# A change to a kernel

A Trainium2 kernel in Tile. Each change is traced through the code before it is run; then its result is given, and at the end why.

## The inputs

From the reference program:

~~~python
D_MODEL = 1024
BATCH = 1
SEQ = 256
DEPTH = 2
CTX_LEN = 256
GRID_W = 64
N_MIXERS = 4
N_MOD = 9
D_FF = 2816
EPS = 1e-6
NEG = -1e30
NA_HEADS = 16
NA_HD = D_MODEL // NA_HEADS
NA_WIN_R = 8
NA_WIN_C = 16
NA_QBLK_C = 16
NA_KBLK_C = NA_QBLK_C + NA_WIN_C
ML_HEADS = 4
ML_HD = D_MODEL // ML_HEADS
ML_CONV = 3
ML_CHUNK = 64
DA_HEADS = 8
DA_HD = D_MODEL // DA_HEADS // 2
DA_QBLK = 128
ROPE_BASE = 10000.0
GLA_HEADS = 4
GLA_DK = D_MODEL // 2 // GLA_HEADS
GLA_DV = D_MODEL // GLA_HEADS
GLA_RANK = 16
GLA_TAU = 16.0
GLA_CHUNK = 64
LAYERS_PER_MIXER = tuple((DEPTH - m + N_MIXERS - 1) // N_MIXERS for m in range(N_MIXERS))
kernel_name = 'hybrid_interleaved_diffusion_block'
_drawn_inputs = setup_inputs
def setup_inputs(seed: int = 0) -> dict:
    key = jax.random.key(seed)
    ks = jax.random.split(key, 32)
    D = D_MODEL
    n_na, n_ml, n_da, n_gla = LAYERS_PER_MIXER
    dk_t = GLA_HEADS * GLA_DK
    def nrm(i, shape, std):
        return std * jax.random.normal(ks[i], shape, jnp.float32)
    def gain(i, shape):
        return 1.0 + nrm(i, shape, 0.02)
    ig_b = nrm(14, (n_ml, 2, 1, ML_HEADS), 0.1)
    fg_b = jax.random.uniform(ks[15], (n_ml, 2, 1, ML_HEADS), jnp.float32, 3.0, 6.0)
    ml_gate_b = jnp.concatenate([ig_b, fg_b], axis=2).reshape(n_ml, 4 * ML_HEADS)
    return {
        'x': nrm(0, (BATCH, SEQ, D), 1.0),
        'c': nrm(1, (BATCH, D), 1.0),
        'ctx': nrm(2, (BATCH, CTX_LEN, D), 1.0),
        'c_ctx': nrm(3, (D,), 1.0),
        'ada_w': nrm(4, (DEPTH, D, N_MOD * D), 0.5 * D ** -0.5),
        'ada_b': nrm(5, (DEPTH, N_MOD * D), 0.01),
        'norm_g': gain(6, (DEPTH, 3, D)),
        'ffn_w13': nrm(7, (DEPTH, 2, D, 2 * D_FF), D ** -0.5),
        'ffn_w2': nrm(8, (DEPTH, 2, D_FF, D), D_FF ** -0.5),
        'final_g': gain(9, (D,)),
        'na_w_kvq': nrm(10, (n_na, D, 3 * D), D ** -0.5),
        'na_rpb': nrm(11, (n_na, NA_HEADS, 2 * NA_WIN_R - 1, 2 * NA_WIN_C - 1), 0.02),
        'na_w_o': nrm(12, (n_na, D, D), D ** -0.5),
        'ml_w_in': nrm(13, (n_ml, D, 4 * D + 4 * ML_HEADS), D ** -0.5),
        'ml_gate_b': ml_gate_b,
        'ml_conv_w': nrm(16, (n_ml, ML_CONV, 2 * D), ML_CONV ** -0.5),
        'ml_norm_g': gain(17, (n_ml, D)),
        'ml_w_o': nrm(18, (n_ml, D, D), D ** -0.5),
        'da_w_kvq': nrm(19, (n_da, D, 3 * D), D ** -0.5),
        'da_lam': nrm(20, (n_da, 4, DA_HD), 0.1),
        'da_norm_g': gain(21, (n_da, D)),
        'da_w_o': nrm(22, (n_da, D, D), D ** -0.5),
        'gla_w_in': nrm(23, (n_gla, D, 2 * dk_t + 2 * D + 2 * GLA_RANK), D ** -0.5),
        'gla_w_gate_up': nrm(24, (n_gla, 2, GLA_RANK, dk_t), GLA_RANK ** -0.5),
        'gla_b_gate': nrm(25, (n_gla, 2, dk_t), 0.1),
        'gla_norm_g': gain(26, (n_gla, D)),
        'gla_w_o': nrm(27, (n_gla, D, D), D ** -0.5),
    }
def setup_inputs(seed=0):
    import zlib
    import numpy as np
    out = dict(_drawn_inputs(seed))
    spreads = {}
    factors = {'ada_b': 4.582,
     'norm_g': 8.0,
     'final_g': 8.099,
     'na_rpb': 64.0,
     'ml_norm_g': 64.0,
     'ml_conv_w': 7.944}
    for name, (base, spread) in spreads.items():
        noise = np.random.default_rng([zlib.crc32(name.encode()), seed]).standard_normal(out[name].shape)
        drawn = base * np.exp(spread * noise) if base else spread * noise
        out[name] = __import__('jax').numpy.asarray(drawn.astype(out[name].dtype))
    for name, factor in factors.items():
        out[name] = (out[name] * factor).astype(out[name].dtype)
    return out
~~~

## The kernel

This version passes the check below. Parts that the changes do not touch are left out, as marked.

~~~python
from contextlib import ExitStack
import numpy as np
import concourse.bass as bass
import concourse.tile as tile
from concourse import mybir
from concourse.masks import make_identity
from concourse._compat import with_exitstack
F32 = mybir.dt.float32
F32R = mybir.dt.float32r
AF = mybir.ActivationFunctionType
ALU = mybir.AluOpType
AX = mybir.AxisListType
P = 128
D = 1024
KD = D // P
NL = 256
NT = 512
DFF = 2816
KF = DFF // P
GROUPS = ((0, 6), (6, 8), (14, 8))
EPS = 1e-6
NEG = -1e30
LAT, CTX = 0, 1
BOTH = (LAT, CTX)
NSPLIT = 4
ML_ORDER = "q0 q1 q2 o0 q3 o1 g k0 v0 k1 v1 k2 v2 k3 v3 o2 o3".split()
ML_NORM = "q1"
HALF = (slice(0, NL), slice(NL, NT))
@with_exitstack
def hybrid_block(ctx: ExitStack, tc: tile.TileContext, h_in, s_in, s_row, ada0, ada, ada_b, norm_g, final_g,
# ... lines 31 to 33 left out
    V, S, G, T = nc.vector, nc.scalar, nc.gpsimd, nc.tensor
    const = ctx.enter_context(tc.tile_pool(name="const", bufs=1))
    big = ctx.enter_context(tc.tile_pool(name="big", bufs=1))
    wp = ctx.enter_context(tc.tile_pool(name="wp", bufs=5))
    tmp = ctx.enter_context(tc.tile_pool(name="tmp", bufs=2))
    ps = ctx.enter_context(tc.tile_pool(name="ps", bufs=1, space=bass.MemoryType.PSUM))
    def acc(shape, name):
        return ps.tile(shape, F32, tag="acc", name=name, bufs=4)
    def ps_s(shape, name):
        return ps.tile(shape, F32, tag="s", name=name, bufs=2)
    def ps_t(shape, name):
        return ps.tile(shape, F32, tag="t", name=name, bufs=2)
    h = big.tile([P, KD, NT], F32, name="h")
    a_h = big.tile([P, KD, NT + 8], F32R, name="a_h")
    a_l = big.tile([P, KD, NT + 8], F32R, name="a_l")
    g_h = big.tile([P, KD, NT], F32R, name="g_h")
    g_l = big.tile([P, KD, NT], F32R, name="g_l")
    A = (a_h, a_l)
    GG = (g_h, g_l)
    sv = const.tile([P, KD, 32], F32, name="sv")
# ... lines 54 to 56 left out
    ab = const.tile([P, 2, 9, KD, 2], F32, name="ab")
    nc.scalar.dma_start(out=ab, in_=ada_b)
    ng = const.tile([P, 2, 3, KD, 2], F32, name="ng")
    nc.scalar.dma_start(out=ng, in_=norm_g)
    fg = const.tile([P, KD], F32, name="fg")
    nc.scalar.dma_start(out=fg, in_=final_g)
    S.activation(out=sv, in_=sv, func=AF.Silu)
    ident = const.tile([P, P], F32, name="ident")
    make_identity(nc, ident)
    ones = const.tile([P, P], F32, name="ones")
    V.memset(ones, 1.0)
    mhalf = const.tile([P, 2], F32, name="mhalf")
    V.memset(mhalf, -0.5)
    mod = [const.tile([P, 9, KD, 2], F32, name=f"mod{i}") for i in range(2)]
    gain = [const.tile([P, 3, KD, 2], F32, name=f"gain{i}") for i in range(2)]
    def quad_load(pool, q):
        us = []
        for kh in range(2):
            u = pool.tile([P, 4, 512], F32, tag="adaw", name=f"adaq{q}_{kh}", bufs=4)
            nc.sync.dma_start(out=u, in_=ada0[q, kh])
            us.append(u)
        return us
    def quad_sum(gt, kh, u):
        for kc in range(4):
            for j in range(4):
                MM(gt[32 * j:32 * j + 32, 0, :], sv[:, 4 * kh + kc, :], u[:, kc, j * P:(j + 1) * P],
                   start=(kh == 0 and kc == 0), stop=(kh == 1 and kc == 3))
    def quad_end(pool, gt, q):
        gs = pool.tile([P, P], F32, tag="gs", name=f"gs{q}", bufs=2)
        V.tensor_copy(out=gs, in_=gt[:, 0, :])
        T.transpose(out=gt[:, 1, :], in_=gs, identity=ident)
        k = slice(2 * q, 2 * q + 2)
        src = gt[:, 1, :].rearrange("p (k m c) -> p k m c", k=2, m=2)[:, :, :, 0:2]
        V.tensor_tensor(out=mod[0][:, 0:2, k, :].rearrange("p m k r -> p k m r"), in0=src,
                        in1=ab[:, 0, 0:2, k, :].rearrange("p m k r -> p k m r"), op=ALU.add)
        V.scalar_tensor_tensor(out=gain[0][:, 0, k, :], in0=mod[0][:, 1, k, :], scalar=1.0, in1=ng[:, 0, 0, k, :],
                               op0=ALU.add, op1=ALU.mult)
    def ada_items(pool, items, bufs):
        sb = pool.tile([P, 2, D], F32, name=f"sb_{items[0][0]}_{items[0][1]}", bufs=1)
        def first():
            nc.sync.dma_start(out=sb, in_=bass.AP(tensor=s_row.tensor, offset=s_row.offset, ap=[[0, P], [1, 2 * D]]))
            S.activation(out=sb, in_=sb, func=AF.Silu)
        def item(li, m, kp, nr):
            u = pool.tile([P, 2, D], F32, tag="adaw", name=f"ada{li}_{m}_{kp}", bufs=bufs)
            nc.sync.dma_start(out=u, in_=ada[li, m, kp])
            for j in range(2):
                for r in range(nr):
                    junk = pool.tile([P, D], F32, tag="junk", name=f"jk{li}_{m}_{kp}_{j}_{r}", bufs=1)
# ... lines 105 to 116 left out
    class Units:
        def __init__(self):
            self.todo, self.ready, self.at, self.raw = [], {}, 0, None
        def plan(self, key, src, n=1024, inner=P):
            self.todo.append((key, src, n, inner))
        def fetch(self):
            if self.raw is None and self.at < len(self.todo):
                key, src, n, c = self.todo[self.at]
                self.raw = wp.tile([P, 2, 1024], F32, tag="raw", name=f"raw_{key}", bufs=2)
                nc.sync.dma_start(out=self.raw[:, 0:src.shape[1], :n], in_=src)
        def load(self):
# ... lines 128 to 134 left out
            for i in range(parts):
                wh = wp.tile([P, 1024], F32R, tag="wh", name=f"wh_{key}_{i}")
                wl = wp.tile([P, 1024], F32R, tag="wl", name=f"wl_{key}_{i}")
# ... lines 138 to 142 left out
            return pins
        def get(self, key, ahead=True):
            while key not in self.ready:
                self.load()
            r = self.ready.pop(key)
            if ahead:
                self.load()
            else:
                self.fetch()
            return r
    units = Units()
    def MM(*args, **kw):
        ins = T.matmul(*args, **kw)
        if in_order:
            tc.keep_in_program_order(ins)
    in_order = []
    def mm3(o, w, x, ks, cols, first=True, last=True):
        ks = list(ks)
        n = 3 * len(ks)
        i = 0
        for k in ks:
            for wi, xi in ((0, 0), (0, 1), (1, 0)):
                MM(o, w[wi][:, k, :], x[xi][:, k, cols], start=(first and i == 0), stop=(last and i == n - 1))
                i += 1
    def spread(main, side):
        done = 0
        for i, f in enumerate(main):
            f()
            while done * len(main) < (i + 1) * len(side):
                side[done]()
                done += 1
    ssq = {}
    def stat(hf, m, tag, apart):
        hm = h[:, m, HALF[hf]]
        if m == 0:
            ssq[hf] = [tmp.tile([P, NL], F32, tag=f"ssq{hf}", name=f"ssq{hf}_{tag}", bufs=1)]
            S.activation(out=ssq[hf][0], in_=hm, func=AF.Square)
            return
        sq = tmp.tile([P, NL], F32, tag="sq", name=f"sq{hf}_{tag}_{m}", bufs=2)
        S.activation(out=sq, in_=hm, func=AF.Square)
        if m == KD - 1 and apart:
            ssq[hf].append(sq)
        else:
            V.tensor_tensor(out=ssq[hf][0], in0=ssq[hf][0], in1=sq, op=ALU.add)
    def rstd_diag(sqs, nfeat, tag):
# ... lines 188 to 191 left out
        ms = tmp.tile([P, 2], F32, tag="ms", name=f"ms_{tag}")
        V.tensor_scalar(out=ms, in0=st, scalar1=1.0 / nfeat, scalar2=EPS, op0=ALU.mult, op1=ALU.add)
        rs = tmp.tile([P, 2], F32, tag="rs", name=f"rs_{tag}")
        G.tensor_tensor(out=rs, in0=ms, in1=mhalf, op=ALU.pow)
        dg = tmp.tile([P, 2, P], F32, tag="dg", name=f"dg_{tag}", bufs=2)
# ... lines 197 to 199 left out
    def rstd_rows(dg, tag):
        bc = ps_s([P, NL], f"bc_{tag}")
        MM(bc, ones, dg.rearrange("p i c -> p (i c)"), start=True, stop=True)
        return bc
    def norm_k(li, n, hf, bc, k):
        tag = f"n{li}_{n}_{hf}_{k}"
        sh = mod[li][:, 3 * n, k, hf:hf + 1]
        u = tmp.tile([P, NL], F32, tag="u", name=f"u_{tag}", bufs=3)
        V.scalar_tensor_tensor(out=u, in0=h[:, k, HALF[hf]], scalar=gain[li][:, n, k, hf:hf + 1], in1=bc,
                               op0=ALU.mult, op1=ALU.mult)
        ah = a_h[:, k, HALF[hf]]
        S.activation(out=ah, in_=u, func=AF.Identity, bias=sh)
        V.scalar_tensor_tensor(out=a_l[:, k, HALF[hf]], in0=u, scalar=sh, in1=ah.bitcast(F32),
                               op0=ALU.add, op1=ALU.subtract)
    def norm_begin(li, n, hf):
        dg = rstd_diag(ssq[hf], D, f"n{li}_{n}_{hf}")
        def rest(ks=range(KD), bc=None):
            if bc is None:
                bc = rstd_rows(dg, f"n{li}_{n}_{hf}")
            for k in ks:
                norm_k(li, n, hf, bc, k)
            return bc
        return rest
    deferred = []
    def run_deferred():
        while deferred:
            deferred.pop(0)()
    anchor = [None]
    def residual(po, li, gm, m, hf, tag, do_stat):
        cols = HALF[hf]
        anchor[0] = V.scalar_tensor_tensor(out=h[:, m, cols], in0=po, scalar=mod[li][:, gm, m, hf:hf + 1],
                                           in1=h[:, m, cols], op0=ALU.mult, op1=ALU.add)
        if do_stat:
            stat(hf, m, tag, hf == CTX or do_stat == "end")
    def scaled(li, n, m):
        gn = gain[li][:, n, m, 0:1]
        hm, xh = h[:, m, HALF[LAT]], a_h[:, m, HALF[CTX]]
        S.activation(out=xh, in_=hm, func=AF.Copy, scale=gn)
        V.scalar_tensor_tensor(out=a_l[:, m, HALF[CTX]], in0=hm, scalar=gn, in1=xh.bitcast(F32), op0=ALU.mult,
                               op1=ALU.subtract)
    def out_proj(li, gm, nk, x, key, halves, nxt=None, begun=(), slot=None, raw=False):
        do_stat = nxt is not None
        nsplit = NSPLIT if do_stat and len(halves) == 2 else 0
        late = []
        full = slice(0, NT) if len(halves) == 2 else HALF[LAT]
        nf = full.stop
        for m in range(KD):
            if m < len(begun):
                po, w, k0 = begun[m]
            else:
                if m % 2 == 0:
                    ws = units.get(f"{key}_{m // 2}", not raw or m < KD - 2)
# ... lines 252 to 255 left out
                w, k0 = ws[m % 2], 0
                po = None
            if m < KD - nsplit:
                if m == 0 and not begun:
                    begun2 = []
                    for w_ in ws:
                        po = acc([P, nf], f"po_{key}_{len(begun2)}")
                        mm3(po, w_, x, range(nk - 1), full, last=False)
                        begun2.append(po)
                if m < 2 and not begun:
                    po, k0 = begun2[m], nk - 1
                if po is None:
                    po = acc([P, nf], f"po_{key}_{m}")
                mm3(po, w, x, range(k0, nk), full, first=(k0 == 0))
                for hf in halves:
                    residual(po[:, HALF[hf]], li, gm, m, hf, key, do_stat)
                if raw:
                    scaled(*nxt, m)
            else:
                po = acc([P, NL], f"pol_{key}_{m}")
                mm3(po, w, x, range(nk), HALF[LAT])
                residual(po, li, gm, m, LAT, key, do_stat)
                late.append((m, w))
        if not do_stat:
# ... lines 280 to 284 left out
        for i, (m, w) in enumerate(late):
            po = acc([P, NL], f"poc_{key}_{m}")
            mm3(po, w, x, range(nk), HALF[CTX])
            residual(po, li, gm, m, CTX, key, do_stat)
            if i == 0:
                rest = norm_begin(*nxt, LAT)
# ... lines 291 to 295 left out
    def ffn_units(f, halves):
        for gi, (j0, nj) in enumerate(GROUPS):
            for j in range(j0, j0 + nj):
                units.plan(f"f{f}u{j}", w13[f, j])
            for mp in range(KD // 2):
                units.plan(f"f{f}g{gi}_{mp}", w2[f][gi][mp], nj * P)
    def ffn(li, fi, halves, items, nxt, first=None):
# ... lines 303 to 305 left out
        with tc.tile_pool(name=f"ffn{f}", bufs=2) as fp:
            if items:
                prep, fill = ada_items(fp, items, 4 if first else 2)
            else:
                prep, fill = None, []
            def slot():
                if fill:
                    with tc.issue_after(anchor[0].ins):
                        fill.pop(0)()
            def glu(pg, pu, j, cols, nm):
                nn = cols.stop - cols.start
                sg = fp.tile([P, nn], F32, tag="sg", name=f"sg_{nm}")
                S.activation(out=sg, in_=pg, func=AF.Silu)
                gg = fp.tile([P, nn], F32, tag="gg", name=f"gg_{nm}")
                V.tensor_tensor(out=gg, in0=sg, in1=pu, op=ALU.mult)
                S.activation(out=g_h[:, j, cols], in_=gg, func=AF.Copy)
                anchor[0] = V.tensor_tensor(out=g_l[:, j, cols], in0=gg, in1=g_h[:, j, cols].bitcast(F32),
                                            op=ALU.subtract)
            def pair(ws, cols, nm, nouter, hook=None):
                nn = cols.stop - cols.start
                accs = [[acc([P, nn], f"p{x}_{tag}_{j}_{nm}") for x in "gu"] for j in range(2)]
                for k in range(nouter):
                    if hook:
                        hook(k)
                    for j in range(2):
                        for x in range(2):
                            mm3(accs[j][x], ws[j][x], A, [k], cols, first=(k == 0), last=False)
                for j in range(2):
                    for x in range(2):
                        mm3(accs[j][x], ws[j][x], A, range(nouter, KD), cols, first=(nouter == 0))
                    glu(accs[j][0], accs[j][1], j, cols, f"{tag}_{j}_{nm}")
            def raw_glu(pg, pu, j, bc, nm):
                sh = fp.tile([P, 2], F32, tag="sh", name=f"sh_{nm}")
                ts = []
                for x, pp in enumerate((pg, pu)):
                    V.tensor_copy(out=sh[:, x:x + 1], in_=pp[:, NL:NL + 1])
                    ts.append(fp.tile([P, NL], F32, tag=f"t{x}", name=f"t{x}_{nm}"))
                    V.tensor_tensor(out=ts[x], in0=pp[:, 0:NL], in1=bc, op=ALU.mult)
                S.activation(out=ts[0], in_=ts[0], func=AF.Silu, bias=sh[:, 0:1])
                V.scalar_tensor_tensor(out=ts[1], in0=ts[1], scalar=sh[:, 1:2], in1=ts[0], op0=ALU.add, op1=ALU.mult)
                gh = g_h[:, j, HALF[LAT]]
                S.activation(out=gh, in_=ts[1], func=AF.Copy)
                anchor[0] = V.tensor_tensor(out=g_l[:, j, HALF[LAT]], in0=ts[1], in1=gh.bitcast(F32), op=ALU.subtract)
            def raw_pair():
                cols = slice(NL, NT + 2)
                with tc.issue_after(anchor[0].ins):
                    ws = [units.get(f"{tag}u{j}") for j in range(2)]
# ... lines 353 to 357 left out
                bc = fp.tile([P, NL], F32, name="bc_rows", bufs=1)
# ... lines 359 to 366 left out
            elif first:
                hook = first(fp)
                ws = [units.get(f"{tag}u{j}") for j in range(2)]
                pair(ws, slice(0, NT), "a", 6, hook)
            else:
                ws = [units.get(f"{tag}u{j}") for j in range(2)]
                pair(ws, HALF[LAT], "l", 5, lambda k: run_deferred() if k == 3 else None)
                pair(ws, HALF[CTX], "c", 0)
            if prep:
                prep()
            slot()
            slot()
            cols = slice(0, NT) if len(halves) == 2 else slice(NL, NT + 2)
            for gi, (j0, nj) in enumerate(GROUPS):
                for j in range(nj):
# ... lines 382 to 389 left out
                    if len(halves) == 2:
                        glu(pg, pu, j, cols, f"{tag}_{ju}")
                    else:
                        raw_glu(pg, pu, j, bc, f"{tag}_{ju}")
                    if j < nj - 1:
                        slot()
                last = gi == len(GROUPS) - 1
                if last and nxt is None:
                    tail(fp, li, gm, nj, f"{tag}g{gi}")
                else:
                    out_proj(li, gm, nj, GG, f"{tag}g{gi}", halves, nxt if last else None, slot=None if last else slot)
            while fill:
                slot()
    def tail(fp, li, gm, nk, key):
        for m in range(KD):
            if m % 2 == 0:
                ws = units.get(f"{key}_{m // 2}")
            po = acc([P, NL], f"po_{key}_{m}")
            mm3(po, ws[m % 2], GG, range(nk), HALF[LAT])
            residual(po, li, gm, m, LAT, key, "end")
            S.activation(out=h[:, m, HALF[CTX]], in_=h[:, m, HALF[LAT]], func=AF.Copy, scale=fg[:, m:m + 1])
        bc = rstd_rows(rstd_diag(ssq[LAT], D, "fin"), "fin")
        for x in range(4):
            k = slice(2 * x, 2 * x + 2)
            o = fp.tile([P, 2, NL], F32, tag="fin", name=f"fin{x}", bufs=4)
            V.tensor_tensor(out=o, in0=h[:, k, HALF[CTX]], in1=bc.unsqueeze(1).to_broadcast([P, 2, NL]), op=ALU.mult)
            (nc.sync if x % 2 else nc.scalar).dma_start(out=out[:, k, :], in_=o)
    def na_units():
        for x in ("v0", "v1", 0, 1, 2, "v2", 3, 4, "v3", 5, 6, 7):
            if isinstance(x, int):
                units.plan(f"kq{x}", na_kq[x])
            else:
                units.plan(f"na{x}", na_v[int(x[1])], inner=NL)
        for mp in range(KD // 2):
            units.plan(f"nao_{mp}", na_o[mp])
    def v_tiles(ws, pv, j, tt):
        i = 0
        for k in range(KD):
            w = ws[k // 4]
            for xi, wi in ((0, 0), (0, 1), (1, 0)):
                MM(pv[:, j, :], A[xi][:, k, tt * P:(tt + 1) * P], w[wi][:, k % 4, :],
                         start=(i == 0), stop=(i == 3 * KD - 1))
                i += 1
    def v_steps(pool, key, bufs, vts, vi, split):
        st = {}
        def go(tt):
            if tt == 0:
                st["w"] = units.get(key)
                vts[vi] = [pool.tile([P, 4, NL], F32R if split else F32, tag=f"v{x}", name=f"{key}_{x}", bufs=bufs)
                           for x in range(1 + split)]
            if tt % 2 == 0:
                st["p"] = acc([P, 2, NL], f"{key}_p{tt}")
            v_tiles(st["w"], st["p"], tt % 2, tt)
            if tt % 2:
                vs = [v[:, tt - 1:tt + 1, :] for v in vts[vi]]
                S.activation(out=vs[0], in_=st["p"], func=AF.Copy)
                if split:
                    V.tensor_tensor(out=vs[1], in0=st["p"], in1=vs[0].bitcast(F32), op=ALU.subtract)
        return [(lambda tt=tt: go(tt)) for tt in range(4)]
    def na_layer(li):
        with tc.tile_pool(name="na", bufs=2) as np_:
            vts, qk = {}, {}
            vst = [v_steps(np_, f"nav{i}", 2, vts, i, False) for i in range(4)]
            def proj_steps(hp):
                st = {}
                def part(x, ks):
                    if x == 0 and ks.start == 0:
                        st["w"] = units.get(f"kq{hp}")
                        b = np_.tile([P, 2, 6, 64], F32, tag="bias", bufs=1, name=f"bias{hp}")
                        nc.scalar.dma_start(out=b, in_=na_b[hp])
                        qk[hp] = {"b": b}
                    if ks.start == 0:
                        st["p"] = acc([P, NT], f"pkq{hp}_{x}")
                    pp = st["p"]
                    mm3(pp, st["w"][x], A, ks, slice(0, NT), first=(ks.start == 0), last=(ks.stop == KD))
                    if ks.stop < KD:
                        return
                    lo, hi = slice(0, 64), slice(64, P)
                    d = qk[hp]
                    if x == 0:
                        ka = np_.tile([P, NT], F32R, tag="ka", bufs=1, name=f"ka{hp}")
                        kb = np_.tile([P, NT], F32R, tag="kb", bufs=1, name=f"kb{hp}")
                        kl = np_.tile([P, NT], F32R, tag="kl", bufs=1, name=f"kl{hp}")
                        S.activation(out=ka[lo], in_=pp[lo], func=AF.Copy)
                        S.activation(out=kb[hi], in_=pp[hi], func=AF.Copy)
                        V.tensor_tensor(out=kl[lo], in0=pp[lo], in1=ka[lo].bitcast(F32), op=ALU.subtract)
                        V.tensor_tensor(out=kl[hi], in0=pp[hi], in1=kb[hi].bitcast(F32), op=ALU.subtract)
                        S.activation(out=ka[hi], in_=pp[lo], func=AF.Copy)
                        S.activation(out=kb[lo], in_=pp[hi], func=AF.Copy)
                        d["k"], d["kl"] = (ka, kb), kl
                    else:
                        qa = np_.tile([P, NT], F32R, tag="qa", bufs=1, name=f"qa{hp}")
                        qb = np_.tile([P, NT], F32R, tag="qb", bufs=1, name=f"qb{hp}")
                        S.activation(out=qa[lo], in_=pp[lo], func=AF.Copy, scale=0.125)
                        S.activation(out=qb[hi], in_=pp[hi], func=AF.Copy, scale=0.125)
                        V.scalar_tensor_tensor(out=qa[hi], in0=pp[lo], scalar=0.125, in1=qa[lo].bitcast(F32),
                                               op0=ALU.mult, op1=ALU.subtract)
                        V.scalar_tensor_tensor(out=qb[lo], in0=pp[hi], scalar=0.125, in1=qb[hi].bitcast(F32),
                                               op0=ALU.mult, op1=ALU.subtract)
                        d["q"] = (qa, qb)
                return [(lambda x=x, ks=ks: part(x, ks)) for x in range(2) for ks in
                        (range(0, 3), range(3, 6), range(6, 8))]
            def attn_steps(hp):
                order = ((0, 0), (0, 1), (1, 0), (1, 1), (0, 2), (1, 2))
                prs, pts = {}, {}
                def score(x):
                    hh, i = order[x]
                    hd = 2 * hp + hh
                    d = qk[hp]
                    rows = slice(64 * hh, 64 * hh + 64)
                    q, k, kl = d["q"][hh], d["k"][hh], d["kl"]
                    sp = ps_s([P, NT], f"sp{hd}_{i}")
                    pr = np_.tile([P, NT], F32, tag="pr", name=f"pr{hd}_{i}", bufs=2)
                    nm = np_.tile([P, 2], F32, tag="nm", name=f"nm{hd}_{i}")
                    sm = np_.tile([P, 2], F32, tag="sm", name=f"sm{hd}_{i}")
                    prs[x] = pr
                    if i < 2:
                        t = slice(i * P, (i + 1) * P)
                        MM(sp, q[:, t], k, start=True, stop=False)
                        MM(sp, q[rows, t], kl[rows, :], start=False, stop=True)
                        j0 = 2 - 2 * i
                        V.tensor_tensor(out=sp[:, 0:NL], in0=sp[:, 0:NL],
                                        in1=d["b"][:, hh, j0:j0 + 4, :].rearrange("p j c -> p (j c)"), op=ALU.add)
                        V.tensor_reduce(out=nm[:, 0:1], in_=sp, axis=AX.X, op=ALU.max, negate=True)
                        S.activation(out=pr, in_=sp, func=AF.Exp, bias=nm[:, 0:1], accum_out=sm[:, 0:1])
                        V.reciprocal(out=sm[:, 0:1], in_=sm[:, 0:1])
                        V.tensor_scalar(out=pr, in0=pr, scalar1=sm[:, 0:1], scalar2=None, op0=ALU.mult)
                        return
                    for ii in range(2):
                        t = slice(NL + ii * P, NL + (ii + 1) * P)
                        c = slice(ii * NL, (ii + 1) * NL)
                        MM(sp[:, c], q[:, t], k[:, NL:NT], start=True, stop=False)
                        MM(sp[:, c], q[rows, t], kl[rows, NL:NT], start=False, stop=True)
                    V.tensor_reduce(out=nm, in_=sp.rearrange("p (i c) -> p i c", i=2), axis=AX.X, op=ALU.max,
                                    negate=True)
                    for ii in range(2):
                        c = slice(ii * NL, (ii + 1) * NL)
                        S.activation(out=pr[:, c], in_=sp[:, c], func=AF.Exp, bias=nm[:, ii:ii + 1],
                                     accum_out=sm[:, ii:ii + 1])
                    V.reciprocal(out=sm, in_=sm)
                    for ii in range(2):
                        c = slice(ii * NL, (ii + 1) * NL)
                        V.tensor_scalar(out=pr[:, c], in0=pr[:, c], scalar1=sm[:, ii:ii + 1], scalar2=None, op0=ALU.mult)
                def flip(x):
                    hh, i = order[x]
                    hd = 2 * hp + hh
                    pr = prs[x]
                    tp = ps_t([P, 4, P], f"tp{hd}_{i}")
                    for kb in range(4):
                        T.transpose(out=tp[:, kb, :], in_=pr[:, kb * P:(kb + 1) * P], identity=ident)
                    if i == 0:
                        pts[hh] = np_.tile([P, 4, NL], F32, tag=f"pt{hh}", name=f"pt{hd}", bufs=1)
                    if i < 2:
                        V.tensor_copy(out=pts[hh][:, :, i * P:(i + 1) * P], in_=tp)
                    else:
                        ptc = np_.tile([P, 2, NL], F32, tag=f"ptc{hh}", name=f"ptc{hd}", bufs=1)
                        S.activation(out=ptc.rearrange("p k (i c) -> p i k c", i=2),
                                     in_=tp.rearrange("p (i k) c -> p i k c", i=2), func=AF.Copy)
                        pts[2 + hh] = ptc
                def pv():
                    po = acc([P, NT], f"pat{hp}")
                    vt = vts[hp // 2][0]
                    vc = (hp % 2) * P
                    for kb in range(4):
                        for hh in range(2):
                            MM(po[64 * hh:64 * hh + 64, 0:NL], vt[:, kb, vc + 64 * hh:vc + 64 * hh + 64],
                                     pts[hh][:, kb, :], start=(kb == 0), stop=(kb == 3))
                    for kb in range(2):
                        for hh in range(2):
                            MM(po[64 * hh:64 * hh + 64, NL:NT], vt[:, 2 + kb, vc + 64 * hh:vc + 64 * hh + 64],
                                     pts[2 + hh][:, kb, :], start=(kb == 0), stop=(kb == 1))
                    S.activation(out=g_h[:, hp, :], in_=po, func=AF.Copy)
                    V.tensor_tensor(out=g_l[:, hp, :], in0=po, in1=g_h[:, hp, :].bitcast(F32), op=ALU.subtract)
                return [lambda: score(0), lambda: score(1), lambda: (score(2), flip(0)),
                        lambda: (score(3), flip(1)), lambda: (score(4), flip(2)), lambda: (score(5), flip(3)),
                        lambda: flip(4), lambda: flip(5), pv]
            begun = []
            def wo_begin():
                res = []
                def go(m, ks):
                    if ks.start == 0:
                        if m % 2 == 0:
                            begun_unit[:] = [units.get(f"nao_{m // 2}")]
                        begun.append((acc([P, NT], f"po_nao_{m}"), begun_unit[0][m % 2], KD - 1))
                    mm3(begun[m][0], begun[m][1], GG, ks, slice(0, NT), first=(ks.start == 0), last=False)
                for m in range(3):
                    for ks in (range(0, 2), range(2, 5), range(5, 7)):
                        res.append(lambda m=m, ks=ks: go(m, ks))
                return res
            vst[0][0]()
            vst[0][1]()
            run_deferred()
# ... lines 582 to 588 left out
            side = {0: proj_steps(1), 1: proj_steps(2), 2: vst[2] + proj_steps(3), 3: proj_steps(4),
                    4: vst[3] + proj_steps(5), 5: proj_steps(6), 6: proj_steps(7), 7: wo_begin()}
            for hp in range(KD):
                spread(attn_steps(hp), side[hp])
            out_proj(li, 5, KD, GG, "nao", BOTH, (li, 2), begun=begun)
    def ml_units():
        for x in ML_ORDER:
            if x == "g":
                units.plan("mlg", ml_g)
                continue
            src = {"o": ml_og, "q": ml_q, "k": ml_k, "v": ml_v}[x[0]]
            units.plan(f"ml{x}", src[int(x[1])], inner=NL if x[0] == "v" else P)
        for mp in range(KD // 2):
            units.plan(f"mlwo_{mp}", ml_o[mp])
    def ml_layer(li):
        with tc.tile_pool(name="ml", bufs=2) as mp_, tc.tile_pool(name="mlc", bufs=1) as mc:
            cw = mc.tile([P, 16, 3], F32, name="cw")
            nc.scalar.dma_start(out=cw, in_=ml_cw)
            gb = mc.tile([P, 1], F32, name="gb")
            nc.scalar.dma_start(out=gb, in_=ml_gb)
            hg = mc.tile([P, KD], F32, name="hg")
            nc.scalar.dma_start(out=hg, in_=ml_ng)
            mask = mc.tile([P, 2, P], F32, name="mlmask")
            nc.scalar.dma_start(out=mask, in_=ml_mask)
            q_h, q_l = g_h[:, :, HALF[CTX]], g_l[:, :, HALF[CTX]]
            osg = h[:, :, HALF[CTX]]
            f0, f1 = slice(0, 32), slice(32, 64)
            def conv_silu(pp, ch, segs, nm):
                y = mp_.tile([P, segs, NL], F32, tag="cy", name=f"cy_{nm}")
                p3 = pp.rearrange("p (s c) -> p s c", s=segs)
                S.activation(out=y, in_=p3, func=AF.Copy, scale=cw[:, ch, 1:2])
                V.scalar_tensor_tensor(out=y[:, :, 1:], in0=p3[:, :, 0:NL - 1], scalar=cw[:, ch, 0:1], in1=y[:, :, 1:],
                                       op0=ALU.mult, op1=ALU.add)
                V.scalar_tensor_tensor(out=y[:, :, 0:NL - 1], in0=p3[:, :, 1:], scalar=cw[:, ch, 2:3],
                                       in1=y[:, :, 0:NL - 1], op0=ALU.mult, op1=ALU.add)
                S.activation(out=y, in_=y, func=AF.Silu)
                return y.rearrange("p s c -> p (s c)")
            def q_part(hd):
                for i, w in enumerate(units.get(f"mlq{hd}")):
                    pp = acc([P, NL], f"mpq{hd}_{i}")
                    mm3(pp, w, A, range(KD), HALF[LAT])
                    ch = 2 * hd + i
                    y = conv_silu(pp, 8 + ch, 1, f"q{hd}_{i}")
                    S.activation(out=q_h[:, ch, :], in_=y, func=AF.Copy)
                    V.tensor_tensor(out=q_l[:, ch, :], in0=y, in1=q_h[:, ch, :].bitcast(F32), op=ALU.subtract)
            vts, kks, begun, readouts = {}, {}, [], {}
            vst = [v_steps(mp_, f"mlv{i}", 2, vts, i, True) for i in range(4)]
            def k_steps(hd):
                st = {}
                def go(i, ks):
                    if ks.start == 0:
                        if i == 0:
                            st["w"] = units.get(f"mlk{hd}")
                            kks[hd] = [mp_.tile([P, 2, NT], F32R, tag=f"k{x}", name=f"mk{x}_{hd}", bufs=1) for x in range(2)]
                        st["p"] = acc([P, NT], f"mpk{hd}_{i}")
                    mm3(st["p"], st["w"][i], A, ks, slice(0, NT), first=(ks.start == 0), last=(ks.stop == KD))
                    if ks.stop == KD:
                        kk = kks[hd]
                        y = conv_silu(st["p"], 2 * hd + i, 2, f"k{hd}_{i}")
                        S.activation(out=kk[0][:, i, :], in_=y, func=AF.Copy)
                        V.tensor_tensor(out=kk[1][:, i, :], in0=y, in1=kk[0][:, i, :].bitcast(F32), op=ALU.subtract)
                return [(lambda i=i, ks=ks: go(i, ks)) for i in range(2) for ks in (range(0, 4), range(4, 8))]
            def og_steps(hd):
                st = {}
                def go(i):
                    if i == 0:
                        st["w"] = units.get(f"mlo{hd}")
                    pp = acc([P, NL], f"mpo{hd}_{i}")
                    mm3(pp, st["w"][i], A, range(KD), HALF[LAT])
                    S.activation(out=osg[:, 2 * hd + i, :], in_=pp, func=AF.Sigmoid)
                return [lambda: go(0), lambda: go(1)]
            def wo_begin():
                res = []
                def go(m, ks):
                    if ks.start == 0:
                        if m % 2 == 0:
                            begun_unit[:] = [units.get(f"mlwo_{m // 2}")]
                        begun.append((acc([P, NL], f"po_mlwo_{m}"), begun_unit[0][m % 2], 6))
                    mm3(begun[m][0], begun[m][1], GG, ks, HALF[LAT], first=(ks.start == 0), last=False)
                for ks in (range(0, 4), range(4, 6)):
                    for m in range(2):
                        res.append(lambda m=m, ks=ks: go(m, ks))
                return res + [lambda: go(2, range(0, 6))]
            for x in ML_ORDER[:ML_ORDER.index("g")]:
                if x[0] == "q":
                    q_part(int(x[1]))
                else:
                    for f in og_steps(int(x[1])):
                        f()
                if x == ML_NORM:
                    run_deferred()
            pg = acc([P, NT], "pgate")
            mm3(pg, units.get("mlg")[0], A, range(KD), slice(0, NT))
            gx = mp_.tile([P, NT], F32, tag="ee", name="gx", bufs=4)
            S.activation(out=gx, in_=pg, func=AF.Identity, bias=gb[:, 0:1])
            R = slice(64, 128)
            e = mp_.tile([P, NT], F32, tag="ee", name="ge", bufs=4)
            u = mp_.tile([P, NT], F32, tag="ee", name="gu", bufs=4)
            ln = mp_.tile([P, NT], F32, tag="ee", name="gln", bufs=4)
# ... lines 688 to 690 left out
            S.activation(out=ln[R], in_=u[R], func=AF.Ln)
            V.scalar_tensor_tensor(out=e[R], in0=u[R], scalar=1.0, in1=e[R], op0=ALU.subtract, op1=ALU.subtract)
            V.tensor_tensor(out=ln[R], in0=ln[R], in1=e[R], op=ALU.subtract)
            lf = mp_.tile([64, NT], F32, tag="o", name="lf", bufs=2)
            V.scalar_tensor_tensor(out=lf, in0=gx[R], scalar=0.0, in1=ln[R], op0=ALU.min, op1=ALU.subtract)
            b = mp_.tile([64, NT], F32, tag="o2", name="b", bufs=1)
            on2 = ones[0:64, 0:1].to_broadcast([64, NL])
# ... lines 698 to 702 left out
            bt = mc.tile([64, 1], F32, name="btot")
            V.tensor_copy(out=bt[f0], in_=b[f0, NT - 1:NT])
            V.tensor_copy(out=bt[f1], in_=b[f1, NL:NL + 1])
            c = mp_.tile([64, NT], F32, tag="wtl", name="c", bufs=1)
            V.tensor_tensor(out=c, in0=gx[0:64], in1=b, op=ALU.subtract)
            V.tensor_scalar(out=c[:, NL:], in0=c[:, NL:], scalar1=bt[:, 0:1], scalar2=None, op0=ALU.add)
            chl = mc.tile([P, NT], F32R, name="chl")
            S.activation(out=chl[0:64], in_=c, func=AF.Copy)
            V.tensor_tensor(out=chl[64:P], in0=c, in1=chl[0:64].bitcast(F32), op=ALU.subtract)
            ident2 = mc.tile([P, 64], F32, name="ident2")
            V.tensor_tensor(out=ident2, in0=ident[:, 0:64], in1=ident[:, 64:P], op=ALU.add)
            m0 = mc.tile([64, 1], F32, name="m0")
            V.tensor_reduce(out=m0, in_=c[:, NL:], axis=AX.X, op=ALU.max)
            xx = mp_.tile([64, 2, NL], F32, tag="wth", name="xx", bufs=1)
            mm = mp_.tile([64, NL], F32, tag="cy", name="mm")
# ... lines 718 to 724 left out
            tmx = mc.tile([P, 2, 2, 64], F32, name="tmx")
            def gate_cols():
                tp = ps_t([P, 4, 64], "tpx")
                for j in range(2):
                    for tt in range(2):
                        T.transpose(out=tp[:, 2 * j + tt, :], in_=xx[:, j, tt * P:(tt + 1) * P],
                                    identity=ident[0:64, 0:64])
                V.tensor_copy(out=tmx.rearrange("p j t c -> p (j t) c"), in_=tp)
            def attn_steps(hd):
                ees, den, w0s, x = {}, {}, {}, {}
                def decay(d):
                    cb = ps_s([P, NT], f"cb{hd}_{d}")
                    r = 32 * d + hd
                    sel = mp_.tile([P, P], F32R, tag="sel", name=f"sel{hd}_{d}", bufs=2)
                    V.tensor_copy(out=sel, in_=ident2[:, r:r + 1].to_broadcast([P, P]))
                    MM(cb, sel, chl, start=True, stop=True)
                    for tt in (1 - d, d):
                        ee = mp_.tile([P, NT], F32, tag="ee", name=f"ee{hd}_{d}_{tt}", bufs=4)
# ... lines 743 to 746 left out
                        elif d:
                            S.activation(out=ee[:, P:], in_=cb[:, P:], func=AF.Exp, bias=off)
                        else:
                            G.memset(ee[:, P:NL], 0.0)
                            S.activation(out=ee[:, 0:P], in_=blk, func=AF.Exp, bias=off)
                            S.activation(out=ee[:, NL:], in_=cb[:, NL:], func=AF.Exp, bias=off)
                        ees[tt, d] = ee
                def score(tt):
                    if tt == 0:
                        den[0] = mp_.tile([P, 2, 2], F32, tag="den", name=f"den{hd}")
                    sp = acc([P, NT], f"msp{hd}_{tt}")
                    kk = kks[hd]
                    n = 0
                    for i in range(2):
                        for q, k in ((q_h, 0), (q_h, 1), (q_l, 0)):
                            MM(sp, q[:, 2 * hd + i, tt * P:(tt + 1) * P], kk[k][:, i, :], start=(n == 0), stop=(n == 5))
                            n += 1
                    for d in range(2):
                        c = slice(P if tt and d else 0, NT)
                        ee = ees[tt, d][:, c]
                        V.scalar_tensor_tensor(out=ee, in0=sp[:, c], scalar=0.0625, in1=ee, op0=ALU.mult,
                                               op1=ALU.mult, accum_out=den[0][:, tt, d:d + 1])
                def combine():
                    dn = den[0]
                    ad = mp_.tile([P, 2, 2], F32, tag="ad", name=f"ad{hd}")
                    V.scalar_tensor_tensor(out=ad, in0=dn, scalar=-1.0, in1=dn, op0=ALU.mult, op1=ALU.max)
                    V.tensor_tensor(out=dn, in0=ad, in1=tmx[:, 1, :, hd:hd + 33:32], op=ALU.max)
                    V.reciprocal(out=dn, in_=dn)
                    for tt in range(2):
                        w0 = ees[tt, 0]
                        S.activation(out=w0, in_=w0, func=AF.Copy, scale=dn[:, tt, 0:1])
                        c = slice(P * tt, NT)
                        V.scalar_tensor_tensor(out=w0[:, c], in0=ees[tt, 1][:, c], scalar=dn[:, tt, 1:2], in1=w0[:, c],
                                               op0=ALU.mult, op1=ALU.add)
                def flip(tt):
                    if tt == 0:
                        x["wt"] = [mp_.tile([P, 4, NL], F32R, tag=f"wt{y}", name=f"wt{y}{hd}", bufs=1) for y in "hl"]
                    tw = ps_t([P, 4, P], f"tw{hd}_{tt}")
                    for kb in range(4):
                        T.transpose(out=tw[:, kb, :], in_=ees[tt, 0][:, kb * P:(kb + 1) * P], identity=ident)
                    th, tl = (t[:, :, tt * P:(tt + 1) * P] for t in x["wt"])
                    S.activation(out=th, in_=tw, func=AF.Copy)
                    V.tensor_tensor(out=tl, in0=tw, in1=th.bitcast(F32), op=ALU.subtract)
                def pv():
                    po = acc([P, 2, NL], f"mpv_{hd}")
                    vt, wt = vts[hd], x["wt"]
                    for i in range(2):
                        n = 0
                        for kb in range(4):
                            for vi, wi in ((0, 0), (0, 1), (1, 0)):
                                MM(po[:, i, :], vt[vi][:, kb, i * P:(i + 1) * P], wt[wi][:, kb, :], start=(n == 0),
                                   stop=(n == 11))
                                n += 1
                    o = mp_.tile([P, 2, NL], F32, tag="o", name=f"mo{hd}", bufs=2)
                    S.activation(out=o, in_=po, func=AF.Copy)
                    s2 = mp_.tile([P, 2, NL], F32, tag="o2", name=f"ms{hd}", bufs=1)
                    S.activation(out=s2, in_=o, func=AF.Square)
                    if hd < 3:
                        V.tensor_tensor(out=s2[:, 0, :], in0=s2[:, 0, :], in1=s2[:, 1, :], op=ALU.add)
                    x["o"], x["s2"] = o, s2
                def readout():
                    o = x["o"]
                    bc = rstd_rows(x["dg"], f"hn{hd}")
                    for i in range(2):
                        ch = 2 * hd + i
                        V.scalar_tensor_tensor(out=o[:, i, :], in0=o[:, i, :], scalar=hg[:, ch:ch + 1], in1=bc,
                                               op0=ALU.mult, op1=ALU.mult)
                        V.tensor_tensor(out=o[:, i, :], in0=o[:, i, :], in1=osg[:, ch, :], op=ALU.mult)
                        gh = g_h[:, ch, HALF[LAT]]
                        S.activation(out=gh, in_=o[:, i, :], func=AF.Copy)
                        V.tensor_tensor(out=g_l[:, ch, HALF[LAT]], in0=o[:, i, :], in1=gh.bitcast(F32), op=ALU.subtract)
                def dg():
                    x["dg"] = rstd_diag([x["s2"][:, i, :] for i in range(1 if hd < 3 else 2)], NL, f"hn{hd}")
# ... lines 820 to 843 left out
    def first(fp):
# ... lines 845 to 849 left out
        for hf in BOTH:
            sq = []
            for x in range(4):
                sq.append(fp.tile([P, 2, NL], F32, tag="sg" if x < 2 else "gg", name=f"sq_{hf}_{x}"))
# ... lines 854 to 856 left out
            ssq[hf] = [tmp.tile([P, NL], F32, tag=f"ssq{hf}", name=f"ssq{hf}_in", bufs=1),
                       tmp.tile([P, NL], F32, tag="sq", name=f"sq{hf}_in", bufs=2)]
# ... lines 859 to 873 left out
        def norms(q):
            if q:
                gt = ps_t([P, 2, P], f"gt{q}")
                for kh in range(2):
                    quad_sum(gt, kh, qs[q][kh])
                quad_end(fp, gt, q)
            for k in (2 * q, 2 * q + 1):
                for hf in BOTH:
                    norm_k(0, 0, hf, bcs[hf], k)
# ... lines 883 to 891 left out
def _feat(v):
    v = np.asarray(v)
    return np.moveaxis(v.reshape(v.shape[:-1] + (KD, P)), -1, 0)
def _cols(w, chunks):
    k = w.shape[0] // P
    t = w.reshape(k, P, -1, P)[:, :, chunks, :]
    return t.transpose(1, 2, 0, 3)
def _units(w, groups):
    return np.stack([_cols(w, g).reshape(P, len(g), -1) for g in groups])
# ... lines 901 to 926 left out
    def vunits(w):
        return w.reshape(2, 4, P, 4, NL).transpose(3, 2, 0, 1, 4).reshape(4, P, 2, 1024)
# ... lines 929 to 957 left out
def build(tc, aps, out):
    aps = dict(aps)
    w2g = [aps.pop(f"w2_{i}") for i in range(len(GROUPS))]
    w2 = [[w2g[gi][f] for gi in range(len(GROUPS))] for f in range(4)]
    hybrid_block(tc, w2=w2, out=out, **aps)
_NAMES = ["x", "c", "ctx", "c_ctx", "ada_w", "ada_b", "norm_g", "ffn_w13", "ffn_w2", "final_g", "na_w_kvq", "na_rpb",
          "na_w_o", "ml_w_in", "ml_gate_b", "ml_conv_w", "ml_norm_g", "ml_w_o"]
def kernel(**inputs):
# ... lines 966 to 969 left out
    aps = {k: nc.dram_tensor(f"in_{k}", a.shape, mybir.dt.from_np(a.dtype), kind="ExternalInput").ap()
           for k, a in arrays.items()}
    out = nc.dram_tensor("out", (P, KD, NL), F32, kind="ExternalOutput").ap()
# ... lines 973 to 978 left out
~~~

## The check

Each version is built for the chip and then run in the instruction-level simulator with its race detector on. The run must end, and the outputs must be finite and agree with the reference within bounds. A version can fail by a data race, a semaphore race, a deadlock, NaN or inf, wrong values, a read of memory that it has not written, or a refusal by the build. The simulator fills memory that was never written with NaN and refuses most reads of bytes that still belong to an earlier tile. Tile gives a tile its slot at its first write; tiles of one tag take their slots in the order in which the code first writes them, while other ready work may be reordered; a deadlock over slots is found when the kernel is built. The race detector takes semaphore waits and drains, with what follows from them, as order. Queue order serves between TensorE's matmuls and transposes, except in the row-tile case below; on another engine it does not order a compute instruction's write after an earlier compute instruction's read, whatever the distance. It also counts as data races, when nothing orders them, two engines on one PSUM bank and 32-partition quadrant, reads included; two matmuls from different row tiles of one tiling mode into one bank and quadrant; and two Pool instructions in which different Q7 cores both read or both write the same 16 partitions, the cores being counted from each operand's start partition. A wait on an engine's compute instruction covers its earlier compute instructions. Most reads of SBUF or PSUM bytes last written under another tensor's name are refused, padding included.

## Change 1, to the kernel above

~~~diff
--- before.py
+++ after.py
@@ -450,6 +450,9 @@
         with tc.tile_pool(name="na", bufs=2) as np_:
             vts, qk = {}, {}
             vst = [v_steps(np_, f"nav{i}", 2, vts, i, False) for i in range(4)]
+            kls = [np_.tile([P, NT], F32R, name=f"kl{x}", bufs=1) for x in "ab"]
+            V.memset(kls[0][64:P], 0.0)
+            V.memset(kls[1][0:64], 0.0)
             def proj_steps(hp):
                 st = {}
                 def part(x, ks):
@@ -469,14 +472,13 @@
                     if x == 0:
                         ka = np_.tile([P, NT], F32R, tag="ka", bufs=1, name=f"ka{hp}")
                         kb = np_.tile([P, NT], F32R, tag="kb", bufs=1, name=f"kb{hp}")
-                        kl = np_.tile([P, NT], F32R, tag="kl", bufs=1, name=f"kl{hp}")
                         S.activation(out=ka[lo], in_=pp[lo], func=AF.Copy)
                         S.activation(out=kb[hi], in_=pp[hi], func=AF.Copy)
-                        V.tensor_tensor(out=kl[lo], in0=pp[lo], in1=ka[lo].bitcast(F32), op=ALU.subtract)
-                        V.tensor_tensor(out=kl[hi], in0=pp[hi], in1=kb[hi].bitcast(F32), op=ALU.subtract)
+                        V.tensor_tensor(out=kls[0][lo], in0=pp[lo], in1=ka[lo].bitcast(F32), op=ALU.subtract)
+                        V.tensor_tensor(out=kls[1][hi], in0=pp[hi], in1=kb[hi].bitcast(F32), op=ALU.subtract)
                         S.activation(out=ka[hi], in_=pp[lo], func=AF.Copy)
                         S.activation(out=kb[lo], in_=pp[hi], func=AF.Copy)
-                        d["k"], d["kl"] = (ka, kb), kl
+                        d["k"] = (ka, kb)
                     else:
                         qa = np_.tile([P, NT], F32R, tag="qa", bufs=1, name=f"qa{hp}")
                         qb = np_.tile([P, NT], F32R, tag="qb", bufs=1, name=f"qb{hp}")
@@ -496,8 +498,7 @@
                     hh, i = order[x]
                     hd = 2 * hp + hh
                     d = qk[hp]
-                    rows = slice(64 * hh, 64 * hh + 64)
-                    q, k, kl = d["q"][hh], d["k"][hh], d["kl"]
+                    q, k, kl = d["q"][hh], d["k"][hh], kls[hh]
                     sp = ps_s([P, NT], f"sp{hd}_{i}")
                     pr = np_.tile([P, NT], F32, tag="pr", name=f"pr{hd}_{i}", bufs=2)
                     nm = np_.tile([P, 2], F32, tag="nm", name=f"nm{hd}_{i}")
@@ -506,7 +507,7 @@
                     if i < 2:
                         t = slice(i * P, (i + 1) * P)
                         MM(sp, q[:, t], k, start=True, stop=False)
-                        MM(sp, q[rows, t], kl[rows, :], start=False, stop=True)
+                        MM(sp, q[:, t], kl, start=False, stop=True)
                         j0 = 2 - 2 * i
                         V.tensor_tensor(out=sp[:, 0:NL], in0=sp[:, 0:NL],
                                         in1=d["b"][:, hh, j0:j0 + 4, :].rearrange("p j c -> p (j c)"), op=ALU.add)
@@ -519,7 +520,7 @@
                         t = slice(NL + ii * P, NL + (ii + 1) * P)
                         c = slice(ii * NL, (ii + 1) * NL)
                         MM(sp[:, c], q[:, t], k[:, NL:NT], start=True, stop=False)
-                        MM(sp[:, c], q[rows, t], kl[rows, NL:NT], start=False, stop=True)
+                        MM(sp[:, c], q[:, t], kl[:, NL:NT], start=False, stop=True)
                     V.tensor_reduce(out=nm, in_=sp.rearrange("p (i c) -> p i c", i=2), axis=AX.X, op=ALU.max,
                                     negate=True)
                     for ii in range(2):
~~~

### Trace

**Step 1. The hunks.**
- Hunk 1: two tiles `kls`, [128, 512] F32R, names `kla` and `klb`, `bufs=1`, made once per layer. VectorE memsets zero `kls[0][64:P]` and `kls[1][0:64]`.
- Hunk 2: the per-`hp` tile of tag `kl` is gone. Its two subtracts now write `kls[0][lo]` and `kls[1][hi]`; `d["kl"]` is gone.
- Hunk 3: `score` takes `kl = kls[hh]`; `rows` is dropped.
- Hunk 4: for `i < 2` the second matmul contracts 128 rows instead of 64.
- Hunk 5: the same for the context scores, columns `NL:NT`. The PSUM tile remains `sp` (tag `s`, 2 slots of one bank).

**Step 2. Are the two tiles really separate?** No `tag` is given. `mod` and `gain` are built in the same way, in a `bufs=1` pool, and the two `mod` tiles are live at once, so the tag follows the given name. `kla` and `klb` get a slot each. SBUF growth is 2048 bytes per partition: two tiles of 2048 replace one. That is small, so no sum is needed.

**Step 3. Arithmetic of the widened contraction, taking the right `hp` for granted.** Head 0: `qa[lo]` is the high part of q and `qa[hi]` its residual. `kls[0][lo]` is k's residual and `kls[0][hi]` is 0. The full product gives q_high·k_low + q_low·0, which is what the 64-row matmul gave. Head 1: `qb[hi]` is high, `qb[lo]` residual, `kls[1][hi]` k's residual, `kls[1][0:64]` zero. It agrees as well. Shapes: stationary [128,128], moving [128,512] or [128,256]; output within one bank. Both are legal.

**Step 4. The memsets.** They write SBUF with a 4-byte dtype from VectorE at start partitions 64 and 0. Zero is exact in any rounding. Whether the builder takes an F32R memset output is shown by no printed line, and the Trainium skill does not say. This stays a small open risk. Every byte of both tiles is written before the first score: half by memset, half by the subtract of `proj_steps(0)`, provided that the left-out lines of `na_layer` run those steps before the loop, as `attn_steps(0)` needs.

**Step 5. Who writes `kls` between two reads of one head pair?** The old `kl` was a new tile per `hp`. A score of `hp` named the tile of `hp`, wherever the code of `hp + 1` stood. Now the name is shared, so code order decides. The loop runs `spread(attn_steps(hp), side[hp])`, and `side[0]` is `proj_steps(1)`, six items: x=0 with ks 0-3, 3-6, 6-8, then x=1 with the same.

Main has nine items. The condition is `done * 9 < (i + 1) * 6`.
- i=0, score(0): 0 < 6, side 0 runs; 9 < 6 fails.
- i=1, score(1): 9 < 12, side 1 runs.
- i=2, score(2) and flip(0): 18 < 18 fails.
- i=3, score(3) and flip(1): 18 < 24, side 2 runs. It is x=0, ks 6-8, which ends with the ACT copies to `ka1`, `kb1` and the subtracts into `kls[0][lo]`, `kls[1][hi]`.
- i=4, score(4): reads `kls[0]`.
- i=5, score(5): reads `kls[1]`.

So in code order the residual of pair 1 is written before the context scores of pair 0 read it. The tracker gives those reads a dependency on the pair 1 writes. Their meaning is already wrong: q and k of heads 0 and 1 with the residuals of heads 2 and 3.

**Step 6. A middle and a late trip.** hp=2 has ten side items; the third proj item is index 6, and i=5 gives 54 < 60, so it runs after score(5). That trip is in order. hp=1, 3, 5 and 6 are like hp=0 (hp=4 like hp=2); hp=7 has no projection. The first trip already meets the trouble.

**Step 7. Can those instructions be scheduled at all?** `ka` and `kb` remain `bufs=1`, with a new tile per pair. The first write of `ka1` is `S.activation(out=ka[lo], ...)`. It needs the slot of `ka0`, which is released after all accessors of `ka0`. Among these is score(4), traced later, at both `ii`. Formerly that was harmless: score(4) needed nothing from pair 1 and simply ran first.

Score(4) now issues, into one bank `sp`:
- M1: `MM(sp[:, 0:256], q, k[:, NL:NT], start=True)`, reads `ka0`
- M2: `MM(sp[:, 0:256], q, kl[:, NL:NT])`, reads `kls[0]` as rewritten for pair 1
- M3: `MM(sp[:, 256:512], q, k[:, NL:NT], start=True)`, reads `ka0`
- M4: the same with `kls[0]`.

M2 waits for the subtract into `kls[0][lo]`. The subtract reads `ka1[lo]`, so it waits for the copy. The copy waits for the release of `ka0`, and so for M3. If M3 is held behind M2, the ring closes: M2, subtract, copy of `ka1`, slot of `ka0`, M3, M2.

**Step 8. Is M3 held behind M2?** They write disjoint columns, but of one PSUM tile and one bank. The tracking is by bank, with queue order between two TensorE instructions, so M3 keeps its place after M2. That closes the ring on every schedule. `MM` also calls `keep_in_program_order` when `in_order` is non-empty; whether it is filled here lies in left-out lines and is not needed. If the builder let M3 pass M2, M3 could release `ka0` and the run would end with step 5's wrong residuals.

**Step 9. Does score(5) have the same ring?** `kb1` needs `kb0` released, whose last reader is score(5)'s second `k` matmul, behind the `kls[1]` matmul, which needs the subtract that reads `kb1[hi]`. It is the same.

**Step 10. Remaining places.** Write after read on `kls` between pairs crosses engines (VectorE after TensorE), and Tile adds those waits; no race. The matmuls no longer use row tiles at all, so no row-tile conflict is added.

**Step 11. Weighing.** The shared `kls` is rewritten for pair 1 before the code of score(4) of pair 0, while `ka` still has one slot. The forecast is a slot cycle found at the build. Second comes wrong values, should matmuls of different columns be free to swap; the F32R memset is a distant third. A pass would need step 5's order to be otherwise, and the printed `spread` fixes it.

Verdict before the run: it deadlocks (chance of passing: 4 in 100).

### Result

The version was refused by the build.

~~~text
AssertionError: memset: ap has dtype dt.float32r, which MEMSET cannot write (the compiler back end fails NEFF generation with NCC_IXCG864, an ISA check); memset a float32 bitcast of the access pattern instead, ap.bitcast(dt.float32), which fills it with the constant's float32 bits (a float32r matmul truncates the low 12 mantissa bits of whatever the tile holds)
  line 975, in kernel: build(tc, aps, out)
  line 963, in build: hybrid_block(tc, w2=w2, out=out, **aps)
  line 888, in hybrid_block: na_layer(0)
  line 454, in na_layer: V.memset(kls[0][64:P], 0.0)
~~~

## Trying a fix

The message says that MEMSET cannot write float32r. Line 454, `V.memset(kls[0][64:P], 0.0)`, passes such a slice, because the change made `kls` F32R; the `kls[1]` memset repeats the slip. Step 4 left this open. Both memsets need a float32 bitcast, which keeps the zeros and the F32R matmul operand. No other printed memset writes F32R. The refusal stops tracing before the fault of steps 5, 7 and 8 can show: pair 1's residuals enter the shared `kls` before `score(4)` of pair 0, while its third matmul still holds `ka0`. A repair must keep adjacent pairs apart. Two sets picked by `hp % 2` do so and still need zeroing only once per layer, whereas one set renewed per pair would need zeroing eight times.

~~~diff
--- before.py
+++ after.py
@@ -451,7 +451,8 @@
             vts, qk = {}, {}
             vst = [v_steps(np_, f"nav{i}", 2, vts, i, False) for i in range(4)]
-            kls = [np_.tile([P, NT], F32R, name=f"kl{x}", bufs=1) for x in "ab"]
-            V.memset(kls[0][64:P], 0.0)
-            V.memset(kls[1][0:64], 0.0)
+            kls = [[np_.tile([P, NT], F32R, tag=f"kl{x}{i}", name=f"kl{x}{i}", bufs=1) for x in "ab"] for i in range(2)]
+            for pads in kls:
+                V.memset(pads[0][64:P].bitcast(F32), 0.0)
+                V.memset(pads[1][0:64].bitcast(F32), 0.0)
             def proj_steps(hp):
                 st = {}
@@ -475,6 +476,7 @@
                         S.activation(out=ka[lo], in_=pp[lo], func=AF.Copy)
                         S.activation(out=kb[hi], in_=pp[hi], func=AF.Copy)
-                        V.tensor_tensor(out=kls[0][lo], in0=pp[lo], in1=ka[lo].bitcast(F32), op=ALU.subtract)
-                        V.tensor_tensor(out=kls[1][hi], in0=pp[hi], in1=kb[hi].bitcast(F32), op=ALU.subtract)
+                        kl = kls[hp % 2]
+                        V.tensor_tensor(out=kl[0][lo], in0=pp[lo], in1=ka[lo].bitcast(F32), op=ALU.subtract)
+                        V.tensor_tensor(out=kl[1][hi], in0=pp[hi], in1=kb[hi].bitcast(F32), op=ALU.subtract)
                         S.activation(out=ka[hi], in_=pp[lo], func=AF.Copy)
                         S.activation(out=kb[lo], in_=pp[hi], func=AF.Copy)
@@ -499,5 +501,5 @@
                     hd = 2 * hp + hh
                     d = qk[hp]
-                    q, k, kl = d["q"][hh], d["k"][hh], kls[hh]
+                    q, k, kl = d["q"][hh], d["k"][hh], kls[hp % 2][hh]
                     sp = ps_s([P, NT], f"sp{hd}_{i}")
                     pr = np_.tile([P, NT], F32, tag="pr", name=f"pr{hd}_{i}", bufs=2)
~~~

The bitcasts give MEMSET a float32 output of the same bytes. Pair `hp + 1` now writes the other set; pair `hp + 2` is projected only within the steps of `hp + 1`, after every score of `hp` in code order, so the ring through `ka0` is gone. The four tiles hold 8192 bytes per partition, 6144 above the original `kl`. The printed `na` tiles are smaller than those of `ml`, so space should suffice. Left-out lines remain the main risk. Chance of passing: 88 in 100.

The patched version passed the check.

The run confirms that the bitcast fills build and that the version with two sets passes; it was not run on a chip. The patch cures the fault for the check and keeps the 128-row contraction, at the price of 6144 more bytes per partition. The `hp % 2` part is not proven alone; its need rests on code order. The printed lines show no other place to mend.

## Why change 1 failed

The rule that decides the case comes from the message: MEMSET must not be given a float32r output, while a float32 view of the same bytes is accepted. The builder tests this as it creates the instruction, before any projection or score of the layer is traced.

What protected the lines before the change is that the old `kl` had no fill at all, and the printed memsets, on `ones`, `mhalf` and `ee`, all write F32 tiles.

On a chip. The build refuses this version, so no program exists and nothing reaches a chip.

The trace in hindsight. Step 4 went wrong. It came to the right line, saw that no printed line showed the builder's acceptance of "an F32R memset output", and still left it as "a small open risk". Its remark that zero is exact in any rounding answers a question of value, not of legality. The printed code held a hint: float32r tiles are written only by `S.activation`, `V.tensor_tensor`, `V.scalar_tensor_tensor` and `V.tensor_copy`. The operand was therefore new, and a build refusal at that line comes before any slot cycle, so step 11 ranked it wrongly.

The `spread` count of step 5 holds, so the order fault of the shared tiles is in the code, but no run reached it. Step 8's ring was likewise never reached, so no build confirms or refutes it. The patched version lacks this fault in either form: the projection of pair 1 writes a set that no score of pair 0 reads.

To carry over. When a change adds a memset, compare the tile's dtype with what MEMSET may write: a float32r tile needs `.bitcast(F32)` on the operand. A legality doubt about a new operand ranks before any scheduling fault where the builder tests it as it creates the instruction, since the build then stops at that line.
